# A change to a kernel

A Trainium2 kernel in raw Bass. Each change is traced through the code before it is run; then its result is given, and at the end why.

## The inputs

From the reference program:

~~~python
D_MODEL = 1024
BATCH = 1
SEQ = 512
DEPTH = 1
CHUNK = 64
CONV_DIM = D_MODEL // 2
CONV_WIDTH = 31
N_HEADS = 8
HEAD_DIM = 64
ATT_DIM = N_HEADS * HEAD_DIM
QBLOCK = 128
D_FF = ((8 * D_MODEL + 3 * 256 - 1) // (3 * 256)) * 256
EPS = 1e-6
IN_COLS = 2 * CONV_DIM + 3 * ATT_DIM + 2 * D_MODEL
MOBA_HEADS = D_MODEL // 128
MOBA_WIDTH = MOBA_HEADS * HEAD_DIM
DIFF_HEADS = D_MODEL // 256
DIFF_QK_WIDTH = DIFF_HEADS * 2 * HEAD_DIM
DIFF_VDIM = 2 * HEAD_DIM
DIFF_WIDTH = DIFF_HEADS * DIFF_VDIM
MIX_WIDTH = MOBA_WIDTH + DIFF_WIDTH
IN_WIDTH = 4 * MOBA_WIDTH + 2 * DIFF_QK_WIDTH + 2 * DIFF_WIDTH
MOBA_BLOCK = 256
MOBA_TOPK = 3
MOBA_QCHUNK = 32
DIFF_QBLOCK = 128
NORM_EPS = 1e-6
NEG_INF = -1e30
_drawn_inputs = setup_inputs
def setup_inputs(seed=0):
    out = dict(first_inputs(seed))
    for name, value in second_inputs(seed + 1).items():
        if name != "x":
            out[name + "_2"] = value
    return out
def setup_inputs(seed=0):
    import zlib
    import numpy as np
    out = dict(_drawn_inputs(seed))
    spreads = {}
    factors = {'conv_ln_b': 4.366,
     'b_conv_branch': 2.746,
     'norm_g_2': 7.524,
     'moba_q_norm_2': 8.0,
     'moba_k_norm_2': 8.0,
     'diff_q_norm_2': 8.0,
     'diff_k_norm_2': 8.0,
     'lambda_q1_2': 8.0,
     'lambda_k1_2': 6.279,
     'lambda_q2_2': 5.84,
     'lambda_k2_2': 8.0,
     'diff_subln_2': 8.0}
    for name, (base, spread) in spreads.items():
        noise = np.random.default_rng([zlib.crc32(name.encode()), seed]).standard_normal(out[name].shape)
        drawn = base * np.exp(spread * noise) if base else spread * noise
        out[name] = __import__('jax').numpy.asarray(drawn.astype(out[name].dtype))
    for name, factor in factors.items():
        out[name] = (out[name] * factor).astype(out[name].dtype)
    return out
~~~

## The kernel

This version passes the check below. Parts that the changes do not touch are left out, as marked.

~~~python
from contextlib import ExitStack
import numpy as np
import concourse.bass as bass
from concourse import mybir
F32 = mybir.dt.float32
F32R = mybir.dt.float32r
BF16 = mybir.dt.bfloat16
ALU = mybir.AluOpType
ACT = mybir.ActivationFunctionType
AX = mybir.AxisListType
P = 128
T = 512
D = 1024
KC = D // P
TB = T // P
CONV = 512
CC = CONV // P
# ... lines 18 to 21 left out
EPS = 1.0e-6
# ... lines 23 to 31 left out
VEC = {}
# ... lines 33 to 39 left out
class Steps:
    def __init__(self, eng, sem):
        self.eng, self.sem, self.base, self.k, self.i, self.per = eng, sem, 0, 0, None, 0
    def do(self, instruction):
        instruction.then_inc(self.sem, 1)
        self.k += 1
        return instruction
    def wait(self, back=0):
        n = self.base + self.k - back
        self.eng.wait_ge(self.sem, n if self.i is None else self.i * self.per + n)
# ... lines 50 to 53 left out
    def leave(self, rounds):
        assert self.k == self.per, f"{self.sem}: {self.k} steps in a round, not {self.per}"
        self.base += self.per * (self.first + rounds)
        self.i, self.k = None, 0
def two_layer_block(nc, xT, vecs, wstream, outT):
    with ExitStack() as ctx:
        at = {}
        top = [-(-nc.sbuf_base // 128) * 128]
        def place(name, shape, dt, offset=None):
            size = int(np.prod(shape[1:])) * (2 if dt == BF16 else 4)
            if offset is None:
                offset = top[0]
                top[0] += -(-size // 128) * 128
            at[name] = offset
            return nc.alloc_sbuf_tensor_at(name, shape, dt, offset=offset)
        def sem(name):
            return ctx.enter_context(nc.semaphore(name))
        ones = place("ones", [P, P], F32)
        ident = place("ident", [P, P], F32)
        head_sel = place("head_sel", [P, 62], F32)
# ... lines 74 to 82 stand in the diff
        b_hi = place("b_hi", [P, KC, T], F32R)
        b_lo = place("b_lo", [P, KC, T], F32R)
        w_raw = place("w_raw", [P, 4, UNIT], F32)
        w_hi = place("w_hi", [P, 2, UNIT], F32R)
        w_lo = place("w_lo", [P, 2, UNIT], F32R)
        vec = place("vec", [P, NVEC], F32)
        ident_bf = place("ident_bf", [P, P], BF16)
        mask_bf = place("mask_bf", [P, P], BF16)
        tri = place("tri", [P, P], F32R)
        neg_ones = place("neg_ones", [P, P], F32R)
        scale_row = place("scale_row", [P, T], F32)
        lam_prod = place("lam_prod", [P, 2, 64], F32, at["vec"] + 4 * VEC["conv_w"])
        arena = top[0]
        limit = nc.sbuf_usable_end
        def arena_map(start=arena):
            pos = [start]
            def put(name, shape, dt):
                size = int(np.prod(shape[1:])) * (2 if dt == BF16 else 4)
                t = place(name, shape, dt, pos[0])
# ... lines 102 to 151 left out
        put = arena_map(at["a_hi"])
# ... lines 153 to 156 left out
        r_exp3 = put("r_exp3", [P, TB, P], F32)
        put = arena_map()
        y_qk = put("y_qk", [P, 16, T], F32)
        v2_tok = put("v2_tok", [P, TB, 2 * CONV], F32)
        dist = put("dist", [P, T], F32)
        second = arena_map(at["dist"] + 4 * T)
        bias_h = place("bias_h", [P, T], F32, at["vec"] + 4 * VEC["lambdas"])
        assert at["bias_h"] + 4 * T <= at["scale_row"]
        att2 = second("att2", [P, 2, T], F32)
# ... lines 166 to 168 left out
        k2_lo = second("k2_lo", [P, T], F32R)
        v2_hi = second("v2_hi", [P, TB, P + 64], F32R)
        v2_lo = second("v2_lo", [P, TB, P + 64], F32R)
        s2 = second("s2", [P, 2, 1280], F32)
# ... lines 173 to 180 stand in the diff
        sel_t = place("sel_t", [P, 16, P], F32R, at["b_lo"] + 4 * 16 * P)
        put = arena_map(at["att2"])
        sq_q = put("sq_q", [P, 16, T], F32)
        put = arena_map(at["pt_hi"])
# ... lines 185 to 188 left out
        out_sb = place("out_sb", [P, KC, T], F32, at["y_qk"])
        ps = ctx.enter_context(nc.psum_tensor("ps", [P, 8, 512], F32))
        psf = ps[:, :, :].rearrange("p b n -> p (b n)")
        gain_loaded, vec_loaded, x_again = sem("gain_loaded"), sem("vec_loaded"), sem("x_again")
        x_loaded = [sem(f"x_loaded{n}") for n in range(KC)]
        half_loaded, half_hi, half_lo = sem("half_loaded"), sem("half_hi"), sem("half_lo")
        raw_loaded = [sem(f"raw_loaded{n}") for n in range(4)]
        hi_ready, lo_ready, units_done = sem("hi_ready"), sem("lo_ready"), sem("units_done")
        consts = sem("consts")
        tile_drained, conv_tiles, m1_ready, att_tiles = sem("tile_drained"), sem("conv_tiles"), sem("m1_ready"), sem("att_tiles")
        split_hi, split_lo = sem("split_hi"), sem("split_lo")
        sq_ready, acc_ready, stat_ready, var_ready, std_ready = (
            sem("sq_ready"), sem("acc_ready"), sem("stat_ready"), sem("var_ready"), sem("std_ready"))
        rexp_ready, row_ready, row_copied = sem("rexp_ready"), sem("row_ready"), sem("row_copied")
        sig_ready = sem("sig_ready")
        vec_step, act_step, pool_step = sem("vec_step"), sem("act_step"), sem("pool_step")
        stage_hi, stage_lo, vstage_hi, vstage_lo = sem("stage_hi"), sem("stage_lo"), sem("vstage_hi"), sem("vstage_lo")
        z_ready, ln_ready, sp_ready = sem("z_ready"), sem("ln_ready"), sem("sp_ready")
        sph_ready, spl_ready, r_ready = sem("sph_ready"), sem("spl_ready"), sem("r_ready")
        pah_ready, pal_ready, lo_clamped = sem("pah_ready"), sem("pal_ready"), sem("lo_clamped")
        av_ready, att_hi_done, att_drained = sem("av_ready"), sem("att_hi_done"), sem("att_drained")
        taps_done, mean_ready, conv_y, ln_var, ln_root = (
            sem("taps_done"), sem("mean_ready"), sem("conv_y"), sem("ln_var"), sem("ln_root"))
        conv_clamped, conv_sig, conv_act = sem("conv_clamped"), sem("conv_sig"), sem("conv_act")
        x_new, sel_ready, dist_ready = sem("x_new"), sem("sel_ready"), sem("dist_ready")
        ssq_ready, rows_var, rows_std, rows_ready = sem("ssq_ready"), sem("rows_var"), sem("rows_std"), sem("rows_ready")
# ... lines 215 to 222 stand in the diff
        out_read, raw_copied, dsq_ready, dss_ready, dvar_ready, drs_ready, d_final, att2_final, mixed_ready = (
            sem("out_read"), sem("raw_copied"), sem("dsq_ready"), sem("dss_ready"), sem("dvar_ready"),
            sem("drs_ready"), sem("d_final"), sem("att2_final"), sem("mixed_ready"))
        pool_held, gap_zeroed = sem("pool_held"), sem("gap_zeroed")
        stored = sem("stored")
        block = ctx.enter_context(nc.Block())
        def col(name, j=0, n=1):
            if isinstance(j, int):
                return vec[:, VEC[name] + j:VEC[name] + j + n]
            return vec[:, bass.ds(j + VEC[name], n)]
        def chunk(buf, j):
            if isinstance(j, int):
                return buf[:, j, :]
            return buf[:, bass.ds(j, 1), :].rearrange("p a n -> p (a n)")
        HEADS = 8
        Z_COL = (0, 512, 1024, 896)
# ... lines 239 to 247 left out
        LN_SQ = (q_raw[:, 0, :], k_raw[:, 0, :], q_raw[:, 1, :], k_raw[:, 1, :])
        ln_v, ln_t, ln_y = q_raw[:, 0, :], q_raw[:, 1, :], k_raw[:, 0, :]
        CONV_E = (q_raw[:, 0, :], q_raw[:, 1, :], k_raw[:, 1, :], k_raw[:, 0, :])
        S_COL = (896, 1024, 512, 0)
        P_COL = (0, 512, 1024, 896)
        CONSTS = 14
        OUT_BANK, PT_BANK, S_BANK, GATE_BANK = 0, 1, 4, 7
        W2_BANKS = (7, 5, 0, 1, 2, 3, 4, 6)
        def is_diff(c):
            return c % 2 == 0
        def chunk_of(c):
            return (4 if is_diff(c) else 0) + c // 2
        def tq_of(c, head=0):
# ... lines 261 to 271 stand in the diff
            def load_x(c):
                sp_eng.dma_start(resid[:, c, :], xT[:, c, :]).then_inc(x_loaded[c], 16)
            sp_eng.dma_start(vec[:, 0:KC], vecs[:, 0:KC]).then_inc(gain_loaded, 16)
            load_x(0)
# ... lines 276 to 301 left out
        def _(pe):
            def products(out, s_hi, s_lo, m_hi, m_lo, first=False, last=False):
                pe.matmul(out, s_hi, m_hi, start=first, stop=False, skip_group_check=True)
                pe.matmul(out, s_hi, m_lo, start=False, stop=False, skip_group_check=True)
                return pe.matmul(out, s_lo, m_hi, start=False, stop=last, skip_group_check=True)
            def unit_tile(n, slot, bank, m_hi, m_lo, chunks=KC, at_chunk=0, first=True, last=True, fresh=None, late=None, middle=None):
                pe.wait_ge(lo_ready, n + 1)
                for c in range(chunks):
# ... lines 310 to 316 left out
                    mm = products(ps[:, bank, :], w_hi[:, slot, w], w_lo[:, slot, w],
# ... lines 318 to 325 left out
            def total(acc, n):
                pe.wait_ge(acc_ready, n)
                for b in range(TB):
                    mm = pe.matmul(ps[:, 6, b:b + 1], acc[:, 0, b * P:(b + 1) * P], ones[:, 0:1],
# ... lines 330 to 334 left out
            def first_four(u0, t0, m_hi, m_lo, x_hi, x_lo, fresh):
# ... lines 336 to 338 left out
                def piece(k, c):
                    mm = products(ps[:, FIRST_BANKS[k], :], *weights(k, c), m_hi[:, c, :], m_lo[:, c, :],
# ... lines 341 to 353 left out
            def spread(r_exp, q):
                pe.wait_ge(rexp_ready, q + 1)
                for b in range(TB):
                    mm = pe.matmul(ps[:, 7, b * P:(b + 1) * P], r_exp[:, b, :], ident[:, :], start=True, stop=True)
                mm.then_inc(row_ready, 1)
            def token_tiles(u0):
                for u in range(4):
                    pe.wait_ge(lo_ready, u0 + u + 1)
                    for kk in range(2):
                        c = 2 * u + kk
                        for b in range(TB):
                            tok = slice(b * P, (b + 1) * P)
                            w = slice(kk * 512, (kk + 1) * 512)
                            mm = products(ps[:, b, :], a_hi[:, c, tok], a_lo[:, c, tok],
# ... lines 368 to 370 left out
            for c in range(KC):
# ... lines 372 to 375 left out
                mm = products(ps[:, 0, :], w_hi[:, 0, w], w_lo[:, 0, w], a_hi[:, c, :], a_lo[:, c, :],
# ... lines 377 to 386 left out
            def scores(h):
                c, rows = h // 2, slice(64 * (h % 2), 64 * (h % 2) + 64)
# ... lines 389 to 395 left out
                for o in Z_COL:
                    mm = pe.matmul(z[:, o:o + P], ident_bf[:, :], mask_bf[:, :], start=False, stop=False, skip_group_check=True)
                mm.then_inc(z_ready, 1)
            def suffix_sums(h):
# ... lines 400 to 405 left out
                for j in range(TB):
                    for j2 in range(j + 1, TB):
                        o = Z_COL[j] + (j2 - j) * P
                        width = (TB - j2) * P
                        for parts in (sp_hi, sp_lo):
                            mm = pe.matmul(z[:, o:o + width], neg_ones[:, :], parts[:, Z_COL[j2]:Z_COL[j2] + width],
                                           start=False, stop=False, skip_group_check=True)
                mm.then_inc(r_ready, 1)
            def weighted_values(h):
# ... lines 415 to 424 left out
                for j in range(TB):
                    w = slice(Z_COL[j], Z_COL[j] + (TB - j) * P)
                    mm = products(ps[:, 7, j * P:T], v_hi[:, j, :], v_lo[:, j, :], pa_hi[:, w], pa_lo[:, w], first=j == 0)
# ... lines 428 to 437 left out
            def half_tile(n, side, bank, m_hi, m_lo, at_chunk, chunks=range(CC)):
                for c in chunks:
                    w = slice((side * CC + c) * P, (side * CC + c + 1) * P)
                    mm = products(ps[:, bank, :], w_hi[:, n % 2, w], w_lo[:, n % 2, w], m_hi[:, at_chunk + c, :], m_lo[:, at_chunk + c, :],
# ... lines 442 to 451 left out
            def conv_mean():
                pe.wait_ge(taps_done, 1)
                pe.wait_ge(tile_drained, CREDIT + T_G + 6)
                for c in range(CC):
                    mm = pe.matmul(ps[:, 0, :], ones[:, :], conv_acc[:, c, :], start=c == 0, stop=c == CC - 1)
                mm.then_inc(mean_ready, 1)
            def conv_square_sum():
                pe.wait_ge(att_drained, 1)
                for c in range(CC):
                    pe.wait_ge(sq_ready, KC + c + 1)
                    mm = pe.matmul(ps[:, 7, :], ones[:, :], LN_SQ[c], start=c == 0, stop=c == CC - 1)
# ... lines 463 to 547 left out
            for j in range(16):
                pe.wait_ge(sq_ready, 5 * KC + CC + j + 1)
                mm = pe.matmul(ps[0:32, 4, :], head_sel[:, 30 - 2 * j:62 - 2 * j], sq_q[:, j, :],
                               start=j == 0, stop=j == 15)
            mm.then_inc(ssq_ready, 1)
            def value_piece(u0, n, rows=False):
# ... lines 554 to 556 left out
                w = slice(kk * 512, (kk + 1) * 512)
                for b in range(TB):
                    tok = slice(b * P, (b + 1) * P)
                    mm = products(ps[:, b, :], a_hi[:, n, tok], a_lo[:, n, tok], w_hi[:, u % 2, w], w_lo[:, u % 2, w],
                                  first=n == 0, last=n == KC - 1)
                    if kk and b == TB - 1:
                        mm.then_inc(units_done, 1)
                    if rows:
                        norm_row(4 * n + b)
            def norm_row(n):
                if n >= 2:
                    pe.wait_ge(nb_used, n - 1)
                j, bank = NORM_ORDER[n], 6 + n % 2
# ... lines 570 to 576 stand in the diff
                if hd:
                    pe.wait_ge(s2_biased, 4 * hd)
                for b in (3, 2, 0, 1):
                    o = S_BANK * 512 + S_COL[b]
                    width = (b + 1) * P
                    tok = slice(b * P, (b + 1) * P)
                    mm = products(psf[:, o:o + width], q2_hi[rows, tok], q2_lo[rows, tok],
                                  k2_hi[rows, 0:width], k2_lo[rows, 0:width], first=b != 0)
# ... lines 585 to 591 stand in the diff
                    for b in range(j, TB):
                        src = S_COL[b] + j * P
                        o = PT_BANK * 512 + P_COL[j] + (b - j) * P
                        mm = pe.transpose(psf[:, o:o + P], s2[:, head, src:src + P], ident[:, :])
# ... lines 596 to 615 stand in the diff
                    pe.wait_ge(lo_ready, U_G2 + c + 1)
                for k in range(4 * half, 4 * half + 4):
                    w = slice(k * P, (k + 1) * P)
                    mm = products(ps[:, GATE_BANK, :], w_hi[:, c % 2, w], w_lo[:, c % 2, w], a_hi[:, k, :], a_lo[:, k, :],
                                  first=k == 0)
                if half:
# ... lines 622 to 628 stand in the diff
                    j = W2_ORDER[n]
                    w = slice(j * P, (j + 1) * P)
                    mm = products(ps[:, W2_BANKS[t], :], w_hi[:, t % 2, w], w_lo[:, t % 2, w], b_hi[:, j, :], b_lo[:, j, :],
                                  first=n == 0, last=n == KC - 1)
                if last == KC:
                    mm.then_inc(units_done, 1)
# ... lines 635 to 641 left out
            for n in range(KC):
                value_piece(U_V2 + 4, n, rows=n < 4)
# ... lines 644 to 651 left out
            for c in range(0, KC, 2):
                more = c + 2 < KC
# ... lines 654 to 657 left out
                if more:
# ... lines 659 to 661 left out
                if more:
# ... lines 663 to 665 left out
                if not more:
# ... lines 667 to 670 left out
                if more:
                    gate_half(c + 2, 0)
                    scores2(c + 3, 0)
                else:
# ... lines 675 to 686 stand in the diff
        @block.scalar
        def _(act):
            A = Steps(act, act_step)
            def split_weights(n4, k, width=UNIT):
# ... lines 691 to 693 left out
                act.activation(w_hi[:, k % 2, 0:width], w_raw[:, k, 0:width], ACT.Copy).then_inc(hi_ready, 1)
            def ahead(n4, k, width=UNIT):
                split_weights(n4 if k < 2 else n4 + 1, (k + 2) % 4, width)
            def std(q):
                act.wait_ge(var_ready, q + 1)
                act.activation(ncol[:, 0, :], ps[:, 6, TB:2 * TB], ACT.Sqrt).then_inc(std_ready, 1)
            def split_first(u, k, hi):
                act.wait_ge(raw_loaded[k], (u // 4 + 1) * 16)
                act.activation(hi, w_raw[:, k, :], ACT.Copy).then_inc(hi_ready, 1)
            def split_next(u, k):
                act.wait_ge(raw_loaded[k], (u // 4 + 2) * 16)
                act.wait_ge(units_done, u + k + 1)
                act.activation(w_hi[:, k, :], w_raw[:, k, :], ACT.Copy).then_inc(hi_ready, 1)
            def row(q, dst):
                act.wait_ge(row_ready, q + 1)
                act.activation(dst[:, :], ps[:, 7, :], ACT.Copy).then_inc(row_copied, 1)
# ... lines 710 to 774 left out
            def head_out(h):
                rows = slice(64 * (h % 2), 64 * (h % 2) + 64)
# ... lines 777 to 931 left out
            def square_q(j, k):
                act.wait_ge(tile_drained, j + (CREDIT + T_Q2 + 1))
                act.activation(chunk(sq_q, j), chunk(y_qk, j), ACT.Square).then_inc(sq_ready, 1)
# ... lines 935 to 948 left out
            def stage_qk2(c):
                act.wait_ge(nb_used, 2 * c + 2)
                if c:
                    act.wait_ge(s2_ready, 2 * c)
                j = chunk_of(c)
                act.activation(q2_hi[:, :], y_qk[:, j, :], ACT.Copy).then_inc(qk2_hi, 1)
# ... lines 955 to 971 stand in the diff
                act.wait_ge(pt_ready, tq + 1)
                if tq:
                    act.wait_ge(av2_ready, tq)
                act.activation(pt_hi[:, :], psf[:, PT_BANK * 512:PT_BANK * 512 + 1280], ACT.Copy).then_inc(pth_ready, 1)
            def gate_sigmoid(c):
                e = gate_e[:, chunk_of(c), :]
                act.wait_ge(gate_clamped, c + 1)
                A.do(act.activation(e, e, ACT.Exp, scale=-1.0))
                A.wait()
                A.do(act.activation(e, e, ACT.Ln, bias=1.0))
                A.wait()
                act.activation(e, e, ACT.Exp, scale=-1.0).then_inc(gate_sig, 1)
            def square_out(c):
                act.wait_ge(raw_copied, c // 2 + 1)
                act.activation(d_sq[:, :], att2[:, 0, :], ACT.Square).then_inc(dsq_ready, 1)
            def first_root(c):
                act.wait_ge(dvar_ready, c // 2 + 1)
                A.do(act.activation(d_y[:, :], d_v[:, :], ACT.Ln))
                A.wait()
                act.activation(d_y[:, :], d_y[:, :], ACT.Exp, scale=-0.5).then_inc(drs_ready, 1)
            def high_mixed(c):
# ... lines 993 to 999 stand in the diff
            split_unit(U_V2 + 2)
            act.wait_ge(rows_ready, 1)
            act.wait_ge(rows_zeroed, 2)
            act.activation(rows_hi[0:32, :], ps[0:32, 5, :], ACT.Copy).then_inc(rows_hi_ready, 1)
# ... lines 1004 to 1013 stand in the diff
            stage_qk2(1)
            for c in range(0, KC, 2):
                more = c + 2 < KC
# ... lines 1017 to 1019 left out
                if c:
                    exponentials(c, 1)
                    gate_sigmoid(c - 1)
                    stage_v2(c)
# ... lines 1024 to 1026 left out
                if more:
# ... lines 1028 to 1030 left out
                stage_v2(c + 1)
# ... lines 1032 to 1035 left out
                if more:
# ... lines 1037 to 1048 left out
        def _(dve):
            V = Steps(dve, vec_step)
            def ts(out, in0, s1, op0, s2_=None, op1=None):
                if op1 is None:
                    return dve.tensor_scalar(out, in0, s1, None, op0)
                return dve.tensor_scalar(out, in0, s1, s2_, op0, op1)
            def tt(out, in0, in1, op):
                return dve.tensor_tensor(out, in0, in1, op)
# ... lines 1057 to 1089 left out
            def add_square(sq, n_sq, c):
                dve.wait_ge(sq_ready, n_sq + c + 1)
                V.wait()
                add = V.do if c < KC - 1 else (lambda x: x.then_inc(acc_ready, 1))
# ... lines 1094 to 1112 left out
            def some_taps(first, last):
                for n in range(first, last):
                    c, k = n // TAPS, n % TAPS
                    src, w = u_pad[:, c, k:k + T], col("conv_w", n)
# ... lines 1117 to 1130 left out
            def glu_drain(n):
                dst = glu_b if n % 2 else glu_a
# ... lines 1133 to 1136 left out
            def qk_drain(n):
                dst = k_raw if n % 2 else q_raw
                drain(dst[:, n // 2, :], None, U_QK + n, QK_BANKS[n % 2])
            def gate_drain(g):
                dst = g_lo8[:, g, :] if g < KC else g_hi8[:, g - KC, :]
# ... lines 1142 to 1159 left out
            def head_low(h):
                rows = slice(64 * (h % 2), 64 * (h % 2) + 64)
# ... lines 1162 to 1296 left out
            def new_residual(q, src, sq, n_sq, gain_post, gain_next, dst_hi, dst_lo, n_hi, r_exp):
# ... lines 1298 to 1303 left out
                for c in range(KC):
                    V.do(tt(src[:, c, :], src[:, c, :], ps[:, 7, :], ALU.mult))
                    V.wait()
                    dve.scalar_tensor_tensor(out=resid[:, c, :], in0=src[:, c, :], scalar=col(gain_post, c),
                                             in1=resid[:, c, :], op0=ALU.mult, op1=ALU.add).then_inc(x_new, 1)
# ... lines 1309 to 1318 left out
            def up_pairs(i, banks):
                for kk in range(2):
# ... lines 1321 to 1324 left out
                    dve.wait_ge(tile_drained, i * 4 + (CREDIT + T_UP + 2 * kk + 2))
                    tt(up_h[:, kk, :], up_u[:, kk, :], up_s[:, kk, :], ALU.mult).then_inc(x_new, 1)
                    dve.wait_ge(split_hi, i * 2 + (3 * KC + CC + kk + 1))
                    low(chunk(h_lo, j), up_h[:, kk, :], chunk(h_hi, j)).then_inc(split_lo, 1)
# ... lines 1329 to 1336 stand in the diff
            V.wait()
            V.do(ts(small[:, 4:5], small[:, 4:5], -LAMBDA_INIT, ALU.add))
            copy_tiles(ffo, sq_f, 3 * KC + CC)
            new_residual(3, ffo, sq_f2, 4 * KC + CC, "g_ffn_post", "g_2", a_hi, a_lo, 3 * KC + CC + FC, r_exp3)
            for k in range(4):
                drain(y_qk[:, k, :], None, U_Q2 + k, FIRST_BANKS[k])
            with dve.Fori(1, 4) as i:
                for k in range(4):
                    drain(chunk(y_qk, i * 4 + k), None, i * 4 + (U_Q2 + k), k)
            dve.wait_ge(ssq_ready, 1)
            rows_v, rows_u = ps[0:32, 5, :], ps[0:32, 4, :]
            ts(rows_v, rows_u, 1.0 / 64, ALU.mult, EPS, ALU.add).then_inc(rows_var, 1)
            dve.wait_ge(rows_std, 1)
            V.do(dve.reciprocal(rows_y[:, :], rows_t[:, :]))
            V.wait()
            V.do(tt(rows_u, rows_v, rows_y[:, :], ALU.mult))
            V.wait()
            V.do(dve.scalar_tensor_tensor(out=rows_u, in0=rows_u, scalar=-0.5, in1=rows_y[:, :], op0=ALU.mult, op1=ALU.mult))
            V.wait()
            dve.scalar_tensor_tensor(out=rows_v, in0=rows_u, scalar=1.5, in1=rows_y[:, :], op0=ALU.add, op1=ALU.mult
# ... lines 1357 to 1359 left out
            def drain_values(u0, at_col):
                dve.wait_ge(units_done, u0 + 4)
                for n in range(TB):
                    ts(v2_tok[:, n, at_col:at_col + CONV], ps[:, n, :], ncol[:, 2, n:n + 1], ALU.mult).then_inc(tile_drained, 1)
            drain_values(U_V2, CONV)
            gains = [small[:, 5:6]] * 4 + [small[:, 6:7]] * 4 + [col("moba_k")] * 4 + [col("diff_k")] * 4
            for n, j in enumerate(NORM_ORDER):
                dve.wait_ge(nb_ready, n + 1)
# ... lines 1368 to 1374 stand in the diff
            def biased(c, head):
                hd = 2 * c + head
                V.wait()
                dve.wait_ge(s2_ready, hd + 1)
                if c:
                    dve.wait_ge(pt_ready, tq_of(c - 1, head) + 1)
                V.do(dve.memset(small[:, 24:25], 0.0))
# ... lines 1382 to 1411 stand in the diff
            def gate2_drain(c):
# ... lines 1413 to 1486 stand in the diff
                tt(out_sb[:, t, :], ps[:, W2_BANKS[t], :], resid[:, t, :], ALU.add).then_inc(tile_drained, 1)
        @block.gpsimd
        def _(pool):
            def low_weights(n4, k, width=UNIT):
# ... lines 1491 to 1495 left out
            pool.memset(ones[:, :], 1.0).then_inc(consts, 1)
            pool.memset(ident[:, :], 0.0).then_inc(consts, 1)
# ... lines 1498 to 1503 left out
            for m in (ident, ident_bf):
                pool.affine_select(out=m[:, :], in_=m[:, :], compare_op=ALU.not_equal, fill=1.0, base=0,
                                   pattern=[[-1, P]], channel_multiplier=1).then_inc(consts, 1)
            pool.affine_select(out=mask_bf[:, :], in_=mask_bf[:, :], compare_op=ALU.is_gt, fill=NEG, base=0,
                               pattern=[[1, P]], channel_multiplier=-1).then_inc(consts, 1)
            pool.affine_select(out=tri_f[:, :], in_=tri_f[:, :], compare_op=ALU.is_ge, fill=0.0, base=0,
# ... lines 1510 to 1518 stand in the diff
            pool.memset(head_sel[0:64, 30:31], 1.0).then_inc(consts, 1)
            pool.wait_ge(consts, 13)
            pool.memset(head_sel[64:P, 31:32], 1.0).then_inc(consts, 1)
            pool.wait_ge(consts, 14)
# ... lines 1523 to 1538 left out
            def conv_clamp(c):
                pool.wait_ge(conv_y, CC + c + 1)
                pool.tensor_scalar(CONV_E[c], conv_acc[:, c, :], col("ln_b", c), -80.0, ALU.add, ALU.max).then_inc(conv_clamped, 1)
# ... lines 1542 to 1611 left out
            def hold():
                held.wait()
                held.do(pool.tensor_tensor(small[:, 28:29], small[:, 26:27], small[:, 27:28], ALU.add))
            def low_of(out, in0, high):
                return pool.tensor_tensor(out, in0, high.bitcast(F32), ALU.subtract)
            def stage_qk(c):
                j = chunk_of(c)
                for n, (dst, src, hi) in enumerate(((q2_lo, j, q2_hi), (k2_lo, KC + j, k2_hi))):
                    pool.wait_ge(qk2_hi, 2 * c + n + 1)
                    hold()
                    low_of(dst[:, :], y_qk[:, src, :], hi[:, :]).then_inc(qk2_lo, 1)
            def stage_v(c):
# ... lines 1624 to 1633 stand in the diff
                pool.tensor_scalar(gate_e[:, j, :], gate_g[:, j, :], -80.0, None, ALU.max).then_inc(gate_clamped, 1)
            def gate_silu(c):
                j = chunk_of(c)
                pool.wait_ge(gate_sig, c + 1)
                pool.tensor_tensor(gate_e[:, j, :], gate_g[:, j, :], gate_e[:, j, :], ALU.mult).then_inc(gate_act, 1)
            def gated_out(c):
                pool.wait_ge(gate_act, c + 1)
                pool.wait_ge(d_final, c // 2 + 1)
                pool.tensor_tensor(att2[:, 0, :], att2[:, 0, :], gate_e[:, chunk_of(c), :], ALU.mult).then_inc(att2_final, 1)
            def mixed_low(c):
                j = chunk_of(c)
                pool.wait_ge(split_hi, 4 * KC + CC + FC + c + 1)
# ... lines 1646 to 1651 stand in the diff
            stage_v(0)
            low_unit(U_V2 + 6)
            low_unit(U_V2 + 7)
# ... lines 1655 to 1658 left out
            for c in range(2, KC, 2):
                more = c + 2 < KC
# ... lines 1661 to 1673 left out
                if more:
# ... lines 1675 to 1720 left out
def kernel(**inputs):
# ... lines 1722 to 1724 left out
    def rows(x):
# ... lines 1726 to 1728 left out
    both = [np.concatenate([a[n][0], a[n][0]])[:, None] for n in ("moba_q_norm_2", "moba_k_norm_2", "diff_q_norm_2", "diff_k_norm_2")]
# ... lines 1730 to 1746 left out
~~~

## The check

Each version is built for the chip and then run in the instruction-level simulator with its race detector on. The run must end, and the outputs must be finite and agree with the reference within bounds. A version can fail by a data race, a semaphore race, a deadlock, NaN or inf, wrong values, a read of memory that it has not written, or a refusal by the build. The simulator fills memory that was never written with NaN and refuses most reads of bytes that still belong to an earlier tile.

## Change 1, to the kernel above

~~~diff
--- before.py
+++ after.py
@@ -74,9 +74,9 @@
         ncol = place("ncol", [P, 4, 4], F32)
         small = place("small", [P, 32], F32)
         smax = place("smax", [P, 2, 4], F32)
-        neg_max = place("neg_max", [P, 2, 4], F32)
-        den = place("den", [P, 2, 4], F32)
-        rden = place("rden", [P, 2, 4], F32)
+        fac = place("fac", [P, 4], F32)
+        den = place("den", [P, 2, 2, 4], F32)
+        rden = place("rden", [P, 4], F32)
         resid = place("resid", [P, KC, T], F32)
         a_hi = place("a_hi", [P, KC, T], F32R)
         a_lo = place("a_lo", [P, KC, T], F32R)
@@ -173,8 +173,12 @@
         pt_hi = second("pt_hi", [P, 1280], F32R)
         pt_lo = second("pt_lo", [P, 1280], F32R)
         d_sq = place("d_sq", [P, T], F32, at["y_qk"] + 4 * T * 4)
-        d_v = place("d_v", [P, T], F32, at["y_qk"] + 4 * T * 12)
         d_y = place("d_y", [P, T], F32, at["y_qk"])
+        vd_hi = place("vd_hi", [P, TB, P], F32R, at["y_qk"] + 4 * T * 12)
+        vd_lo = place("vd_lo", [P, TB, 2 * CONV], F32R, at["v2_tok"])
+        d_v = place("d_v", [P, T], F32, at["y_qk"] + 4 * T * 13)
+        rx_d = place("rx_d", [P, TB, P], F32, at["y_qk"] + 4 * T * 8)
+        rx_m = place("rx_m", [P, TB, P], F32, at["y_qk"] + 4 * T * 5)
         gate_g = place("gate_g", [P, KC, T], F32, at["b_lo"])
         gate_e = place("gate_e", [P, KC, T], F32, at["b_hi"])
         sel_f = place("sel_f", [P, 16, P], F32, at["b_lo"])
@@ -215,8 +219,9 @@
         rows_zeroed, rows_hi_ready, rows_split = sem("rows_zeroed"), sem("rows_hi_ready"), sem("rows_split")
         nb_ready, nb_used = sem("nb_ready"), sem("nb_used")
         lam_sum, lam_exp = sem("lam_sum"), sem("lam_exp")
-        s2_ready, s2_biased, max_ready, p2_exp, p2_norm = (
-            sem("s2_ready"), sem("s2_biased"), sem("max_ready"), sem("p2_exp"), sem("p2_norm"))
+        s2_ready, s2_biased, p2_exp, p2_joined = (
+            sem("s2_ready"), sem("s2_biased"), sem("p2_exp"), sem("p2_joined"))
+        rx_ready, row2_ready, row2_used = sem("rx_ready"), sem("row2_ready"), sem("row2_used")
         qk2_hi, qk2_lo, v2_hi_ready, v2_lo_ready = sem("qk2_hi"), sem("qk2_lo"), sem("v2_hi_ready"), sem("v2_lo_ready")
         pt_ready, pth_ready, ptl_ready, av2_ready = sem("pt_ready"), sem("pth_ready"), sem("ptl_ready"), sem("av2_ready")
         gate_clamped, gate_sig, gate_act = sem("gate_clamped"), sem("gate_sig"), sem("gate_act")
@@ -261,11 +266,15 @@
             return 3 * (c // 2) + (0 if is_diff(c) else 1 + head)
         W2_ORDER = tuple(chunk_of(c) for c in range(KC))
         NORM_ORDER = tuple(j for c in range(KC) for j in (chunk_of(c), KC + chunk_of(c)))
-        def value_parts(c, buf, src):
-            if is_diff(c):
-                return buf[:, :, 0:P], src
-            return (buf[:, :, :].rearrange("p b (h f) -> p b h f", f=64)[:, :, 0:3:2, :],
-                    src.rearrange("p b (h f) -> p b h f", f=64))
+        def half_of(c, head):
+            return head if is_diff(c) else 1 - head
+        def kind_of(c):
+            return 0 if is_diff(c) else 1
+        def chunk_values(c, buf):
+            j = chunk_of(c)
+            return buf[:, :, j * P:(j + 1) * P]
+        def by_heads(buf):
+            return buf.rearrange("p b (h f) -> p b h f", f=64)
         FIRST_BANKS = (4, 5, 2, 3)
         @block.sync
         def _(sp_eng):
@@ -570,7 +579,8 @@
                 pe.matmul(ps[:, bank, :], sel_t[:, j, :], rows_hi[:, :], start=True, stop=False)
                 pe.matmul(ps[:, bank, :], sel_t[:, j, :], rows_lo[:, :], start=False, stop=True).then_inc(nb_ready, 1)
             def scores2(c, head):
-                rows = slice(64 * head, 64 * head + 64)
+                at_row = 64 * half_of(c, head)
+                rows = slice(at_row, at_row + 64)
                 hd = 2 * c + head
                 if head == 0:
                     pe.wait_ge(qk2_lo, 2 * c + 2)
@@ -585,7 +595,12 @@
                 mm.then_inc(s2_ready, 1)
             def transposes(c, head=0):
                 tq = tq_of(c, head)
-                pe.wait_ge(p2_norm, tq + 1)
+                if is_diff(c):
+                    pe.wait_ge(p2_joined, c // 2 + 1)
+                    if c:
+                        pe.wait_ge(row2_used, c // 2)
+                else:
+                    pe.wait_ge(p2_exp, 2 * c + head + 1)
                 if tq:
                     pe.wait_ge(ptl_ready, tq)
                 for j in range(TB):
@@ -596,20 +611,31 @@
                 mm.then_inc(pt_ready, 1)
             def values2(c, head=0):
                 tq = tq_of(c, head)
-                cols = slice(64 * head, 64 * head + P)
+                at_col = 64 * half_of(c, head)
+                if is_diff(c):
+                    v_hi2, v_lo2 = vd_hi, chunk_values(c, vd_lo)
+                else:
+                    v_hi2, v_lo2 = v2_hi[:, :, at_col:at_col + P], v2_lo[:, :, at_col:at_col + P]
                 if head == 0:
                     pe.wait_ge(v2_lo_ready, c + 1)
                     if not is_diff(c):
-                        pe.wait_ge(gap_zeroed, c // 2 + 1)
-                    if c:
-                        pe.wait_ge(out_read, c)
+                        pe.wait_ge(gap_zeroed, 2)
+                        pe.wait_ge(dvar_ready, c // 2 + 1)
+                    elif c:
+                        pe.wait_ge(out_read, c // 2)
                 pe.wait_ge(ptl_ready, tq + 1)
                 for j in range(TB):
                     width = (TB - j) * P
                     w = slice(P_COL[j], P_COL[j] + width)
-                    mm = products(ps[:, OUT_BANK, j * P:T], v2_hi[:, j, cols], v2_lo[:, j, cols],
+                    mm = products(ps[:, OUT_BANK, j * P:T], v_hi2[:, j, :], v_lo2[:, j, :],
                                   pt_hi[:, w], pt_lo[:, w], first=j == 0 and head == 0)
                 mm.then_inc(av2_ready, 1)
+            def den_rows(c):
+                pe.wait_ge(rx_ready, c + 1)
+                pe.wait_ge(ptl_ready, tq_of(c, 1) + 1)
+                for b in range(TB):
+                    mm = pe.transpose(ps[:, PT_BANK, b * P:(b + 1) * P], rx_m[:, b, :], ident[:, :])
+                mm.then_inc(row2_ready, 1)
             def gate_half(c, half):
                 if half == 0:
                     pe.wait_ge(tile_drained, CREDIT + T_G2 + c)
@@ -622,7 +648,12 @@
                     mm.then_inc(units_done, 1)
             def square_sum(c):
                 pe.wait_ge(dsq_ready, c // 2 + 1)
-                pe.matmul(ps[:, OUT_BANK, :], ones[:, :], d_sq[:, :], start=True, stop=True).then_inc(dss_ready, 1)
+                pe.wait_ge(rx_ready, c + 1)
+                pe.matmul(ps[:, OUT_BANK, :], ones[:, :], d_sq[:, :], start=True, stop=False, skip_group_check=True)
+                for b in range(TB):
+                    mm = pe.matmul(ps[:, OUT_BANK, b * P:(b + 1) * P], rx_d[:, b, :], ident[:, :], start=False,
+                                   stop=b == TB - 1, skip_group_check=True)
+                mm.then_inc(dss_ready, 1)
             def out_chunks(t, first, last):
                 for n in range(first, last):
                     pe.wait_ge(mixed_ready, n + 1)
@@ -675,12 +706,13 @@
                     pe.wait_ge(s2_biased, 4 * 16)
                     pe.wait_ge(lo_ready, U_W2 + 2)
                     out_chunks(1, 0, KC - 2)
+                den_rows(c + 1)
                 values2(c + 1, 1)
                 if more:
                     transposes(c + 2)
             out_chunks(0, KC - 2, KC)
             out_chunks(1, KC - 2, KC)
-            pe.wait_ge(out_read, KC)
+            pe.wait_ge(out_read, KC // 2)
             for t in range(2, KC):
                 pe.wait_ge(lo_ready, U_W2 + t + 1)
                 out_chunks(t, 0, KC)
@@ -955,17 +987,21 @@
                 act.activation(k2_hi[:, :], y_qk[:, KC + j, :], ACT.Copy).then_inc(qk2_hi, 1)
             def stage_v2(c):
                 act.wait_ge(tile_drained, CREDIT + T_V2 + (4 if is_diff(c) else 8))
-                if c:
-                    act.wait_ge(av2_ready, tq_of(c))
-                j = chunk_of(c)
-                dst, src = value_parts(c, v2_hi, v2_tok[:, :, j * P:(j + 1) * P])
-                act.activation(dst, src, ACT.Copy).then_inc(v2_hi_ready, 1)
+                if c == 0:
+                    act.wait_ge(qk2_lo, 2)
+                if c > 1:
+                    act.wait_ge(av2_ready, tq_of(c - 2, 1) + 1 if not is_diff(c) else tq_of(c - 2) + 1)
+                src = chunk_values(c, v2_tok)
+                if is_diff(c):
+                    act.activation(vd_hi[:, :, :], src, ACT.Copy).then_inc(v2_hi_ready, 1)
+                else:
+                    act.activation(by_heads(v2_hi[:, :, :])[:, :, 0:3:2, :], by_heads(src), ACT.Copy).then_inc(v2_hi_ready, 1)
             def exponentials(c, head):
-                act.wait_ge(max_ready, 2 * c + head + 1)
-                for b in (3, 2, 0, 1):
+                for n, b in enumerate((3, 2, 0, 1)):
+                    act.wait_ge(s2_biased, 4 * (2 * c + head) + n + 1)
                     w = slice(S_COL[b], S_COL[b] + (b + 1) * P)
-                    e = act.activation(s2[:, head, w], s2[:, head, w], ACT.Exp,
-                                       bias=neg_max[:, head, b:b + 1], accum_out=den[:, head, b:b + 1])
+                    e = act.activation(s2[:, head, w], s2[:, head, w], ACT.Exp, scale=-1.0,
+                                       bias=smax[:, head, b:b + 1], accum_out=den[:, kind_of(c), half_of(c, head), b:b + 1])
                 e.then_inc(p2_exp, 1)
             def high_probs(c, head=0):
                 tq = tq_of(c, head)
@@ -993,7 +1029,7 @@
                 if is_diff(c):
                     act.wait_ge(att2_final, c // 2 + 1)
                 else:
-                    act.wait_ge(out_read, c + 1)
+                    act.wait_ge(out_read, c // 2 + 1)
                 act.activation(b_hi[:, chunk_of(c), :], att2[:, c % 2, :], ACT.Copy).then_inc(split_hi, 1)
             act.wait_ge(rows_var, 1)
             act.activation(rows_t[:, :], ps[0:32, 5, :], ACT.Sqrt).then_inc(rows_std, 1)
@@ -1004,10 +1040,10 @@
             act.preload_act_table_set("natural_log_exp_and_others")
             for n in (3, 4, 5):
                 split_unit(U_V2 + n)
-            stage_v2(0)
             stage_qk2(0)
             split_unit(U_V2 + 6)
             split_unit(U_V2 + 7)
+            stage_v2(0)
             split_unit(U_G2)
             exponentials(0, 0)
             exponentials(0, 1)
@@ -1329,8 +1365,8 @@
             up_pairs(0, FIRST_BANKS)
             with dve.Fori(1, FC // 2) as i:
                 up_pairs(i, range(4))
-            ts(small[:, 5:6], col("moba_q"), 0.125, ALU.mult)
-            ts(small[:, 6:7], col("diff_q"), 0.125, ALU.mult)
+            ts(small[:, 5:6], col("moba_q"), -0.125, ALU.mult)
+            ts(small[:, 6:7], col("diff_q"), -0.125, ALU.mult)
             ts(small[:, 7:8], col("subln"), 1.0 - LAMBDA_INIT, ALU.mult)
             dve.wait_ge(lam_exp, 1)
             V.do(tt(small[:, 4:5], small[:, 3:4], small[:, 2:3], ALU.subtract))
@@ -1368,7 +1404,7 @@
                 dve.scalar_tensor_tensor(out=y_qk[:, j, :], in0=ps[:, 6 + n % 2, :], scalar=gains[j], in1=y_qk[:, j, :],
                                          op0=ALU.mult, op1=ALU.mult).then_inc(nb_used, 1)
             def slopes(c, head=0):
-                n = 16 + c // 2 if is_diff(c) else 8 + 2 * (c // 2) + head
+                n = 9 + c if is_diff(c) else 7 + c
                 if 2 * c + head:
                     dve.wait_ge(s2_biased, 4 * (2 * c + head))
                 V.do(ts(bias_h[:, :], dist[:, :], small[:, n:n + 1], ALU.mult))
@@ -1382,30 +1418,37 @@
                 for b in (3, 2, 0, 1):
                     w = slice(S_COL[b], S_COL[b] + (b + 1) * P)
                     dve.tensor_tensor_reduce(out=s2[:, head, w], in0=psf[:, S_BANK * 512 + w.start:S_BANK * 512 + w.stop],
-                                             in1=bias_h[:, (3 - b) * P:T], scale=1.0, scalar=-3.0e38,
-                                             op0=ALU.add, op1=ALU.max,
+                                             in1=bias_h[:, (3 - b) * P:T], scale=1.0, scalar=3.0e38,
+                                             op0=ALU.add, op1=ALU.min,
                                              accum_out=smax[:, head, b:b + 1]).then_inc(s2_biased, 1)
-                dve.wait_ge(s2_biased, 4 * (hd + 1))
-                ts(neg_max[:, head, :], smax[:, head, :], -1.0, ALU.mult).then_inc(max_ready, 1)
-            def normalised(c, head):
-                dve.wait_ge(p2_exp, 2 * c + head + 1)
-                V.do(dve.reciprocal(rden[:, head, :], den[:, head, :]))
-                V.wait()
-                if is_diff(c) and head:
-                    V.do(ts(rden[:, 1, :], rden[:, 1, :], small[:, 4:5], ALU.mult))
-                    V.wait()
+            def joined(c):
+                dve.wait_ge(p2_exp, 2 * c + 2)
+                V.do(dve.reciprocal(rden[:, :], den[:, 0, 1, :]))
+                V.wait()
+                V.do(dve.scalar_tensor_tensor(out=fac[:, :], in0=rden[:, :], scalar=small[:, 4:5], in1=den[:, 0, 0, :],
+                                              op0=ALU.mult, op1=ALU.mult))
+                V.wait()
                 for b in (3, 2, 0, 1):
                     w = slice(S_COL[b], S_COL[b] + (b + 1) * P)
-                    r = rden[:, head, b:b + 1]
-                    if not is_diff(c):
-                        x = ts(s2[:, head, w], s2[:, head, w], r, ALU.mult)
-                    elif head == 0:
-                        V.do(ts(s2[:, 0, w], s2[:, 0, w], r, ALU.mult))
-                    else:
-                        x = dve.scalar_tensor_tensor(out=s2[:, 0, w], in0=s2[:, 1, w], scalar=r, in1=s2[:, 0, w],
-                                                     op0=ALU.mult, op1=ALU.add)
-                if not is_diff(c) or head:
-                    x.then_inc(p2_norm, 1)
+                    x = dve.scalar_tensor_tensor(out=s2[:, 0, w], in0=s2[:, 1, w], scalar=fac[:, b:b + 1], in1=s2[:, 0, w],
+                                                 op0=ALU.mult, op1=ALU.add)
+                x.then_inc(p2_joined, 1)
+            def den_small(c):
+                dve.wait_ge(p2_exp, 2 * c + 2)
+                if is_diff(c):
+                    V.do(dve.scalar_tensor_tensor(out=den[:, 0, 0, :], in0=den[:, 0, 0, :], scalar=P * EPS, in1=den[:, 0, 0, :],
+                                                  op0=ALU.mult, op1=ALU.mult))
+                else:
+                    V.do(dve.reciprocal(den[:, 1, :, :], den[:, 1, :, :]))
+            def den_spread(c):
+                V.wait()
+                dve.wait_ge(qk2_lo, 4 if is_diff(c) else 6)
+                if is_diff(c):
+                    r = den[:, 0, 0, :].rearrange("p (b o) -> p b o", o=1).to_broadcast([P, TB, P])
+                    dve.tensor_copy(rx_d[:, :, :], r).then_inc(rx_ready, 1)
+                else:
+                    r = den[:, 1, :, :].rearrange("p h (b o) -> p b h o", o=1).to_broadcast([P, TB, 2, 64])
+                    dve.tensor_copy(by_heads(rx_m[:, :, :]), r).then_inc(rx_ready, 1)
             def low_probs(c, head=0):
                 dve.wait_ge(pth_ready, tq_of(c, head) + 1)
                 low(pt_lo[:, :], psf[:, PT_BANK * 512:PT_BANK * 512 + 1280], pt_hi[:, :]).then_inc(ptl_ready, 1)
@@ -1413,74 +1456,73 @@
                 dve.wait_ge(units_done, U_G2 + c + 1)
                 tt(gate_g[:, chunk_of(c), :], ps[:, GATE_BANK, :], scale_row[:, :], ALU.mult).then_inc(tile_drained, 1)
             def gated(c):
-                dve.wait_ge(gate_act, c + 1)
+                dve.wait_ge(row2_used, c // 2 + 1)
                 dve.wait_ge(av2_ready, tq_of(c, 1) + 1)
                 if c > 1:
                     dve.wait_ge(mixed_ready, c - 1)
                 tt(att2[:, 1, :], ps[:, OUT_BANK, :], gate_e[:, chunk_of(c), :], ALU.mult).then_inc(out_read, 1)
+            def gate_row(c):
+                g = gate_e[:, chunk_of(c), :]
+                dve.wait_ge(gate_act, c + 1)
+                dve.wait_ge(row2_ready, c // 2 + 1)
+                tt(g, ps[:, PT_BANK, :], g, ALU.mult).then_inc(row2_used, 1)
             def raw_out(c):
                 dve.wait_ge(av2_ready, tq_of(c) + 1)
                 if c:
                     dve.wait_ge(mixed_ready, c - 1)
                 dve.tensor_copy(att2[:, 0, :], ps[:, OUT_BANK, :]).then_inc(raw_copied, 1)
-                V.do(dve.memset(v2_hi[:, :, 64:P].bitcast(F32), 0.0))
-                dve.memset(v2_lo[:, :, 64:P].bitcast(F32), 0.0).then_inc(gap_zeroed, 1)
             def variance(c):
                 dve.wait_ge(dss_ready, c // 2 + 1)
-                ts(d_v[:, :], ps[:, OUT_BANK, :], 1.0 / P, ALU.mult, EPS, ALU.add).then_inc(dvar_ready, 1)
-                dve.wait_ge(dvar_ready, c // 2 + 1)
-                dve.memset(small[:, 25:26], 0.0).then_inc(out_read, 1)
+                ts(d_v[:, :], ps[:, OUT_BANK, :], 1.0 / P, ALU.mult).then_inc(dvar_ready, 1)
             def root(c):
                 dve.wait_ge(drs_ready, c // 2 + 1)
                 V.do(tt(d_sq[:, :], d_y[:, :], d_y[:, :], ALU.mult))
-                V.wait()
+                V.do(dve.scalar_tensor_tensor(out=d_y[:, :], in0=att2[:, 0, :], scalar=small[:, 7:8], in1=d_y[:, :],
+                                              op0=ALU.mult, op1=ALU.mult))
+                V.wait(back=1)
                 V.do(dve.scalar_tensor_tensor(out=d_sq[:, :], in0=d_sq[:, :], scalar=-0.5, in1=d_v[:, :],
                                               op0=ALU.mult, op1=ALU.mult))
                 V.wait()
-                V.do(dve.scalar_tensor_tensor(out=d_y[:, :], in0=d_sq[:, :], scalar=1.5, in1=d_y[:, :],
-                                              op0=ALU.add, op1=ALU.mult))
-                V.wait()
-                dve.scalar_tensor_tensor(out=att2[:, 0, :], in0=att2[:, 0, :], scalar=small[:, 7:8], in1=d_y[:, :],
-                                         op0=ALU.mult, op1=ALU.mult).then_inc(d_final, 1)
+                dve.scalar_tensor_tensor(out=att2[:, 0, :], in0=d_sq[:, :], scalar=1.5, in1=d_y[:, :],
+                                         op0=ALU.add, op1=ALU.mult).then_inc(d_final, 1)
             dve.wait_ge(dist_ready, 2)
             slopes(0)
             biased(0, 0)
             biased(0, 1)
             drain_values(U_V2 + 4, 0)
-            normalised(0, 0)
-            normalised(0, 1)
-            slopes(1, 0)
+            joined(0)
+            den_small(0)
             biased(1, 0)
+            den_spread(0)
             low_probs(0)
             for c in range(0, KC, 2):
                 more = c + 2 < KC
                 slopes(c + 1, 1)
-                normalised(c + 1, 0)
                 biased(c + 1, 1)
                 if more:
                     slopes(c + 2)
                 gate2_drain(c)
                 raw_out(c)
+                low_probs(c + 1, 0)
                 if more:
                     biased(c + 2, 0)
-                normalised(c + 1, 1)
-                low_probs(c + 1, 0)
-                if more:
-                    normalised(c + 2, 0)
+                den_small(c + 1)
+                den_spread(c + 1)
                 variance(c)
                 gate2_drain(c + 1)
                 if more:
                     biased(c + 2, 1)
-                    root(c)
+                root(c)
                 low_probs(c + 1, 1)
                 if more:
-                    normalised(c + 2, 1)
-                    slopes(c + 3, 0)
+                    joined(c + 2)
+                    den_small(c + 2)
+                gate_row(c + 1)
+                if more:
                     biased(c + 3, 0)
-                else:
-                    root(c)
                 gated(c + 1)
                 if more:
+                    den_spread(c + 2)
                     low_probs(c + 2)
             for t in range(KC):
                 dve.wait_ge(units_done, U_W2 + t + 1)
@@ -1510,9 +1552,7 @@
                                pattern=[[-1, P]], channel_multiplier=1).then_inc(consts, 1)
             pool.memset(u_pad[:, :, 0:TAPS - 1], 0.0)
             for h in range(8):
-                pool.memset(small[:, 8 + h:9 + h], 2.0 ** -(h + 1))
-            for h in range(4):
-                pool.memset(small[:, 16 + h:17 + h], 2.0 ** (-2 * (h + 1)))
+                pool.memset(small[:, 8 + h:9 + h], -2.0 ** -(h + 1))
             pool.wait_ge(consts, 11)
             pool.tensor_copy(tri[:, :], tri_f[:, :]).then_inc(consts, 1)
             pool.wait_ge(consts, 12)
@@ -1624,10 +1664,12 @@
                 j = chunk_of(c)
                 pool.wait_ge(v2_hi_ready, c + 1)
                 hold()
-                src = v2_tok[:, :, j * P:(j + 1) * P]
-                dst, src_ = value_parts(c, v2_lo, src)
-                high, _ = value_parts(c, v2_hi, src)
-                low_of(dst, src_, high).then_inc(v2_lo_ready, 1)
+                src = chunk_values(c, v2_tok)
+                if is_diff(c):
+                    low_of(chunk_values(c, vd_lo), src, vd_hi[:, :, :]).then_inc(v2_lo_ready, 1)
+                else:
+                    low_of(by_heads(v2_lo[:, :, :])[:, :, 0:3:2, :], by_heads(src),
+                           by_heads(v2_hi[:, :, :])[:, :, 0:3:2, :]).then_inc(v2_lo_ready, 1)
             def gate_clamp(c):
                 j = chunk_of(c)
                 pool.wait_ge(tile_drained, CREDIT + T_G2 + c + 1)
@@ -1646,6 +1688,9 @@
                 hold()
                 low_of(b_lo[:, j, :], att2[:, c % 2, :], b_hi[:, j, :]).then_inc(mixed_ready, 1)
             held.do(pool.memset(small[:, 26:28], 0.0))
+            pool.wait_ge(ssq_ready, 1)
+            pool.memset(v2_hi[:, :, 64:P].bitcast(F32), 0.0).then_inc(gap_zeroed, 1)
+            pool.memset(v2_lo[:, :, 64:P].bitcast(F32), 0.0).then_inc(gap_zeroed, 1)
             for n in range(2, 6):
                 low_unit(U_V2 + n)
             stage_qk(0)
~~~

### Trace

1. Hunks in order.
   - Memory: `neg_max` goes, `fac` and `den[P,2,2,4]` come. `vd_hi` sits on y_qk chunk 12, `vd_lo` on `v2_tok`, `d_v` on chunk 13, `rx_d` on chunk 8, `rx_m` on chunk 5.
   - Semaphores: `max_ready` and `p2_norm` go; `p2_joined`, `rx_ready`, `row2_ready`, `row2_used` come.
   - Helpers: `half_of`, `kind_of`, `chunk_values`, `by_heads`.
   - PE: `scores2`, `transposes`, `values2` and `square_sum` change; `den_rows` is new (bank 1); `out_read` counts halve.
   - ACT: `stage_v2` is moved and has new waits; `exponentials` reads `smax`; `high_mixed` gets a new count.
   - DVE: gains and slopes are negated, max becomes min, and `joined`, `den_small`, `den_spread`, `gate_row`, `root` and the loop order change.
   - Pool: slope columns, `stage_v`, and one-time gap memsets.

2. Sign. Gains of -0.125 and slopes of `-2.0 ** -(h + 1)` make s2 the negated score. The minimum m goes to `smax`, and `scale=-1.0, bias=smax` gives exp(m - s), which is exp(score - max). A masked entry becomes large and positive, so its exponential is zero.

3. Does the slope column match the head? Diff c=0 uses column 9 (2^-2), c=2 column 11, c=6 column 15 (2^-8), matching the removed `2.0 ** (-2 * (h + 1))`. For moba c=1, head 0 is half 1 by `half_of`, whose slope is column 9, still in `bias_h` from `slopes(0)`. Then `slopes(1, 1)` loads 7+1=8 for half 0. Rows (`at_row`), value columns (`at_col`) and `den` all use the same half.

4. Algebra. `fac` = small4·den0/den1, so the joined row is den0 times the old one. `square_sum` adds rx_d = P·EPS·den0² through the identity: out[m,n] = rx_d[n,m], one value per token. Times 1/P this is den0²(var + EPS), so the root cancels den0. The first matmul there has `start=True` over the bank and the next four `start=False`, which the Trainium skill's PSUM page says accumulate where the bits are set. For moba, the transposed `rx_m` carries 1/den by feature half and multiplies `gate_e`.

5. y_qk overlays. c=0 uses q4/k12, c=1 q0/k8, c=2 q5/k13.
   - `vd_hi` on 12: `stage_v2(0)` follows `stage_qk2(0)` on ACT and waits `qk2_lo, 2`, so Pool's read of k12 is over.
   - `rx_d` on 8: waits `qk2_lo` 4.
   - `rx_m` on 5: waits 6.
   - `d_v` on 13: `variance(0)` follows `biased(2, 0)`, whose `s2_ready` 5 needs `scores2(2, 0)`, which waits `qk2_lo` 6.
   - `out_sb` takes chunks 0 to 7 only after `row2_ready` and `dss_ready` have been consumed on DVE.

6. `vd_lo` is written in place over its own `v2_tok` chunk after `v2_hi_ready`, so ACT has read it; each diff chunk has its own columns. `drain_values(U_V2 + 4, 0)` writes columns 0 to 511, disjoint from 512 on. `vd_hi` is reused at c=2 after av2_ready ≥ tq_of(0)+1 = 1, and that value product waited on Pool's `v2_lo_ready`. Moba c=3 waits tq_of(1,1)+1 = 3.

7. The gap. Who zeroes columns 64:128 before the first moba product? Pool does, after `ssq_ready`, so the overlaid `sq_q` has been read; two increments meet `gap_zeroed, 2`. Nothing writes the gap afterwards, since diff chunks moved to vd. Pool's wait cannot starve PE: the low parts U_V2+2 onward are consumed after the ssq matmuls.

8. Does moving `stage_v2(0)` behind split 6 and 7 close a cycle? Those splits need units U_V2+4 and +5 finished, whose low parts are Pool's range(2, 6), before `stage_v(0)`. Low 6 and 7 come after `stage_v(0)`, and PE needs them only later. No cycle.

9. Bank 0. Moba `values2` waits dvar_ready c//2+1 (the variance read); diff c=2 waits out_read 1, from `gated(1)`. Final `out_read, KC // 2` = 4 equals the four `gated` calls. `high_mixed(7)` also waits 4.

10. Bank 1. `den_rows(c+1)` waits `ptl_ready` of head 1, so the PT tile is drained. `rx_ready` counts 1, 2, 3… in the order 0, 1, 2…, so `den_rows(1)` needs 2 and `square_sum(2)` needs 3. `transposes(2)` waits row2_used 1. W2 tile 3 in bank 1 is behind `gated(7)`, itself behind `row2_used` 4.

11. `den` and `smax` are reused. `exponentials(2, 0)` overwrites den[:,0,0] after `biased(2, 0)`, later on DVE than `den_spread(0)`. `smax[:, head]` is rewritten after `pt_ready` of chunk c-1, which follows `p2_joined` or `p2_exp` of its readers. `rx_d` is rewritten after `dss_ready`, `rx_m` after the previous `row2_ready`.

12. Same-engine hazards in `root`. The second instruction overwrites `d_y` while the first reads it, with no wait between. `V.wait(back=1)` covers the first's result d_sq, and the final `V.wait()` covers d_y and d_sq. What remains is write-after-read between neighbours on DVE. The Trainium skill calls that queue strict FIFO, and its stale-data warning concerns reads after writes. `slopes` self-waits in a similar place, so this pair stays the thinnest spot. In `joined`, `den_small` and `den_spread`, every read after write has a `V.wait()`.

13. Loop order for deadlock, c=0. DVE now does `low_probs(1, 0)` before `biased(2, 0)`; it needs `transposes(1, 0)`, which needs p2_exp 3 and ptl_ready 1, then `high_probs(1, 0)`. The ACT lines placing that call are left out; nothing printed makes it depend on `biased(2, 0)`. `gate_row(1)` needs gate_act 2: ACT's next trip runs `exponentials(2, 1)` then `gate_sigmoid(1)`, fed by `biased(2, 1)` and `gate2_drain(1)`, both earlier. `den_rows(1)` precedes `transposes(2)` on PE. At c=6 the `more` calls drop and `root(6)` still follows `variance(6)`.

14. Legality. `gate_row` has one PSUM input; Pool touches SBUF only; F32R operands are written as F32R or zeroed through a bitcast. Buffer growth is padding-sized.

15. No fault is established. The riskiest new access is `vd_hi` over the k chunk of c=0, closed by `act.wait_ge(qk2_lo, 2)`; the residual doubts are the unwaited `d_y` overwrite in `root` and the unseen ACT order. The forecast is a pass.

Verdict before the run: it passes the check (chance of passing: 77 in 100).

### Result

The version passed the check. It also gave the right result on a Trainium2 chip.

## Why change 1 passed

A near version failed with a data race:

~~~text
PsumBankConflict: PSUM bank conflict (core 0): PE WRITE(ps) and the earlier Activation READ(ps) both use PSUM bank 3, partitions 0-31, and nothing orders them: the earlier instruction is Activation instruction #444 and engine PE is only synchronized with Activation instructions through #443.
Prior Instruction I-5553 : ACT Activation wait:S[av2_ready]>=1 out=[dt.float32r@pt_hi_128_set:[[1280, 128], [1, 1280]]] in=[dt.float32@ps_set+512:[[4096, 128], [1, 1280]], 0, 1, 0] func=ActivationFunctionType.Copy  update:S[pth_ready]++1
[cut]
~~~

From that version to this one (the hunks that bear on the fault; 5 others are left out):

~~~diff
--- before.py
+++ after.py
@@ -275,7 +276,4 @@
         def by_heads(buf):
             return buf.rearrange("p b (h f) -> p b h f", f=64)
-        spare = ps[:, 3:7:3, 256:512]
-        def halves(x):
-            return x.rearrange("p (h n) -> p h n", h=2)
         FIRST_BANKS = (4, 5, 2, 3)
         @block.sync
@@ -621,5 +621,5 @@
                     if not is_diff(c):
                         pe.wait_ge(gap_zeroed, 2)
-                        pe.wait_ge(raw_copied, c // 2 + 1)
+                        pe.wait_ge(dvar_ready, c // 2 + 1)
                     elif c:
                         pe.wait_ge(out_read, c // 2)
@@ -633,7 +633,7 @@
             def den_rows(c):
                 pe.wait_ge(rx_ready, c + 1)
-                pe.wait_ge(d_final, c // 2 + 1)
+                pe.wait_ge(ptl_ready, tq_of(c, 1) + 1)
                 for b in range(TB):
-                    mm = pe.transpose(spare[:, b // 2, b % 2 * P:(b % 2 + 1) * P], rx_m[:, b, :], ident[:, :])
+                    mm = pe.transpose(ps[:, PT_BANK, b * P:(b + 1) * P], rx_m[:, b, :], ident[:, :])
                 mm.then_inc(row2_ready, 1)
             def gate_half(c, half):
@@ -650,12 +650,8 @@
                 pe.wait_ge(dsq_ready, c // 2 + 1)
                 pe.wait_ge(rx_ready, c + 1)
-                if c:
-                    pe.wait_ge(row2_used, c // 2)
-                for n in range(2):
-                    pe.matmul(spare[:, n, :], ones[:, :], d_sq[:, n * 256:(n + 1) * 256], start=True, stop=False,
-                              skip_group_check=True)
-                    for b in range(2):
-                        mm = pe.matmul(spare[:, n, b * P:(b + 1) * P], rx_d[:, 2 * n + b, :], ident[:, :], start=False,
-                                       stop=b == 1, skip_group_check=True)
+                pe.matmul(ps[:, OUT_BANK, :], ones[:, :], d_sq[:, :], start=True, stop=False, skip_group_check=True)
+                for b in range(TB):
+                    mm = pe.matmul(ps[:, OUT_BANK, b * P:(b + 1) * P], rx_d[:, b, :], ident[:, :], start=False,
+                                   stop=b == TB - 1, skip_group_check=True)
                 mm.then_inc(dss_ready, 1)
             def out_chunks(t, first, last):
~~~

The place most exposed is where `square_sum` writes its PSUM result. The message names Activation instruction #444, reading 1280 columns from `ps_set+512` with `av2_ready` >= 1. That is `high_probs(1, 0)` (tq = 1), covering flat columns 512 to 1791: banks 1, 2 and the first half of bank 3.

The near version put the sums in `spare = ps[:, 3:7:3, 256:512]`, the upper halves of banks 3 and 6. These are disjoint columns but the same bank 3. The message does not name the PE instruction; `square_sum(0)` is likely, since its printed waits, `dsq_ready` and `rx_ready`, do not cover #444. Both the message and the Trainium skill's PSUM page decide by bank and 32-partition quadrant, not by address.

Here `pe.matmul(ps[:, OUT_BANK, :], ones[:, :], d_sq[:, :], start=True, ...)` uses bank 0, outside the PT tile. `dsq_ready` follows `raw_copied`, so DVE has finished reading bank 0. `pe.wait_ge(dvar_ready, c // 2 + 1)` then holds the next `values2` until the variance is read. `den_rows` does write bank 1, but behind `pe.wait_ge(ptl_ready, tq_of(c, 1) + 1)`, after both readers of the PT tile.

The trace in hindsight. The forecast was right. Steps 9 and 10 decided it: bank 0 is held by `dvar_ready`, bank 1 by `ptl_ready`. Step 9 leaves out why `square_sum` may write bank 0 at all, namely `raw_copied` before `dsq_ready`. 

The trace ranked `vd_hi` over chunk 12 as the riskiest access; the near run points to bank sharing instead. Steps 7, 8 and 13 lean on left-out lines: the consumers of the low weight parts, the body of `split_unit`, and the ACT position of `high_probs(1, 0)`. The check passing settles the build and deadlock doubts, and the `d_y` overwrite of step 12 for the simulator; the chip gave the right result too.

To carry over. When a change puts a matmul result in the unused columns of a PSUM bank, list every other engine's access to that bank and quadrant, and find the wait that orders each one; disjoint columns do not help.
